# First-modulation stage: ordering among the PE column turns into PSUM bank 7, the DVE reads of them and the ACT consumer

A Trainium2 kernel in raw Bass, reviewed for correctness before it was run.

## The reference

~~~python
import jax, jax.numpy as jnp
from jax import lax
import numpy as np
D_MODEL = 2048
BATCH = 1
SEQ = 256
DEPTH = 1
CTX_LEN = 256
GRID_W = 64
N_BRANCH = 4
BRANCH_W = D_MODEL // N_BRANCH
GROUP_W = 128
N_GROUPS = BRANCH_W // GROUP_W
N_IN_SLICES = 8
IN_W = N_IN_SLICES * BRANCH_W
POOL_WINDOWS = (2, 4, 8, 16)
CHUNK = 128
CONV_W = 4
LRU_C = 8.0
NA_HEADS = N_GROUPS
NA_HEAD_DIM = GROUP_W
NA_WIN_R = 8
NA_WIN_C = 16
D_FF = -(-(8 * D_MODEL) // (3 * 256)) * 256
EPS = 1e-6
NEG_INF = -1e30
kernel_name = "hybrid_pool_sgu_rglru_natten_gated_merge"
def rms_norm(x, g):
    xf = x.astype(jnp.float32)
    y = xf * lax.rsqrt(jnp.mean(xf * xf, axis=-1, keepdims=True) + EPS)
    return (y * g.astype(jnp.float32)).astype(x.dtype)
def layer_norm(x, g):
    xf = x.astype(jnp.float32)
    xc = xf - jnp.mean(xf, axis=-1, keepdims=True)
    y = xc * lax.rsqrt(jnp.mean(xc * xc, axis=-1, keepdims=True) + EPS)
    return (y * g.astype(jnp.float32)).astype(x.dtype)
def adaln(cond, w_mod, b_mod):
    m = (jax.nn.silu(cond) @ w_mod + b_mod).reshape(cond.shape[:-1] + (6, D_MODEL))
    return tuple(jnp.expand_dims(m[..., i, :], -2) for i in range(6))
def modulate(xn, shift, scale):
    return xn * (1.0 + scale) + shift
def heads(z):
    return z.reshape(z.shape[0], z.shape[1], NA_HEADS, NA_HEAD_DIM)
def block_diag_linear(z, w, b):
    B, L, _ = z.shape
    y = jnp.einsum('blgc,gcd->blgd', z.reshape(B, L, N_GROUPS, GROUP_W), w)
    return y.reshape(B, L, BRANCH_W) + b
def pool_branch(z, w_pool, pool_scale):
    B, L, _ = z.shape
    zf = z.astype(jnp.float32)
    cs = jnp.concatenate([jnp.zeros((B, 1, BRANCH_W), jnp.float32), jnp.cumsum(zf, axis=1)], axis=1)
    t = jnp.arange(L)
    outs = []
    for gi, w in enumerate(POOL_WINDOWS):
        lo = jnp.clip(t - w // 2, 0, L)
        hi = jnp.clip(t + w // 2, 0, L)
        sl = slice(gi * GROUP_W, (gi + 1) * GROUP_W)
        csg = cs[..., sl]
        mean = (csg[:, hi] - csg[:, lo]) / (hi - lo).astype(jnp.float32)[None, :, None]
        outs.append(mean - zf[..., sl])
    pooled = jnp.concatenate(outs, axis=-1).astype(z.dtype)
    y = jnp.einsum('blgc,gcd->blgd', pooled.reshape(B, L, N_GROUPS, GROUP_W), w_pool)
    return y.reshape(B, L, BRANCH_W) * pool_scale
def spatial_gating(u, v, ln_g, w_sp, b_sp):
    B, L, _ = v.shape
    vn = layer_norm(v, ln_g).reshape(B, L // CHUNK, CHUNK, N_GROUPS, GROUP_W)
    mixed = jnp.einsum('gpq,bnqgc->bnpgc', w_sp, vn) + b_sp.T[None, None, :, :, None]
    return u * mixed.reshape(B, L, BRANCH_W)
def centred_depthwise_conv(z, w, b):
    L = z.shape[1]
    left = CONV_W // 2
    zp = jnp.pad(z, ((0, 0), (left, CONV_W - 1 - left), (0, 0)))
    out = zp[:, 0:L] * w[0] + b
    for k in range(1, CONV_W):
        out = out + zp[:, k:k + L] * w[k]
    return out
def _affine_combine(lhs, rhs):
    a_l, b_l = lhs
    a_r, b_r = rhs
    return a_l * a_r, a_r * b_l + b_r
def rg_lru(z, w_r, b_r, w_i, b_i, lam, h0, reverse):
    r = jax.nn.sigmoid(block_diag_linear(z, w_r, b_r).astype(jnp.float32))
    i = jax.nn.sigmoid(block_diag_linear(z, w_i, b_i).astype(jnp.float32))
    log_a = -LRU_C * r * jax.nn.softplus(-lam.astype(jnp.float32))
    a = jnp.exp(log_a)
    b = jnp.sqrt(-jnp.expm1(2.0 * log_a)) * (i * z.astype(jnp.float32))
    a_cum, b_cum = lax.associative_scan(_affine_combine, (a, b), axis=1, reverse=reverse)
    return a_cum * h0[:, None, :] + b_cum
def neighbourhood_attention(q, k, v, k_ctx, v_ctx, rpb):
    B, L, H, Dh = q.shape
    rows = L // GRID_W
    wr = min(NA_WIN_R, rows)
    r_idx = jnp.arange(rows)
    key_rows = jnp.clip(r_idx - wr // 2, 0, rows - wr)[:, None] + jnp.arange(wr)[None, :]
    col = jnp.arange(GRID_W)
    col_start = jnp.clip(col - NA_WIN_C // 2, 0, GRID_W - NA_WIN_C)
    col_ok = (col[None, :] >= col_start[:, None]) & (col[None, :] < col_start[:, None] + NA_WIN_C)
    qg = q.reshape(B, rows, GRID_W, H, Dh)
    kg = k.reshape(B, rows, GRID_W, H, Dh)[:, key_rows]
    vg = v.reshape(B, rows, GRID_W, H, Dh)[:, key_rows]
    scale = Dh ** -0.5
    s_loc = jnp.einsum('brqhd,brjkhd->brhqjk', qg, kg).astype(jnp.float32) * scale
    d_row = key_rows - r_idx[:, None] + (NA_WIN_R - 1)
    d_col = jnp.clip(col[None, :] - col[:, None] + (NA_WIN_C - 1), 0, 2 * NA_WIN_C - 2)
    bias = rpb[:, d_row[:, None, :, None], d_col[None, :, None, :]]
    s_loc = s_loc + jnp.moveaxis(bias, 0, 1)[None].astype(jnp.float32)
    s_loc = jnp.where(col_ok[:, None, :], s_loc, NEG_INF).reshape(B, rows, H, GRID_W, wr * GRID_W)
    s_ctx = jnp.einsum('brqhd,bkhd->brhqk', qg, k_ctx).astype(jnp.float32) * scale
    p = jax.nn.softmax(jnp.concatenate([s_loc, s_ctx], axis=-1), axis=-1).astype(q.dtype)
    p_loc = p[..., :wr * GRID_W].reshape(B, rows, H, GRID_W, wr, GRID_W)
    p_ctx = p[..., wr * GRID_W:]
    out = jnp.einsum('brhqjk,brjkhd->brqhd', p_loc, vg) + jnp.einsum('brhqk,bkhd->brqhd', p_ctx, v_ctx)
    return out.reshape(B, L, H * Dh)
def context_attention(q, k, v):
    B, C, H, Dh = q.shape
    s = jnp.einsum('bqhd,bkhd->bhqk', q, k).astype(jnp.float32) * (Dh ** -0.5)
    p = jax.nn.softmax(s, axis=-1).astype(q.dtype)
    return jnp.einsum('bhqk,bkhd->bqhd', p, v).reshape(B, C, H * Dh)
def merge_branches(h, ys, w_branch, w_gate, w_out):
    merged = jax.nn.sigmoid(h @ w_gate[:, 0]) * (ys[0] @ w_branch[0])
    for n in range(1, N_BRANCH):
        merged = merged + jax.nn.sigmoid(h @ w_gate[:, n]) * (ys[n] @ w_branch[n])
    return merged @ w_out
def swiglu(h, w_g, w_u, w_d):
    return (jax.nn.silu(h @ w_g) * (h @ w_u)) @ w_d
def setup_inputs(seed: int = 0) -> dict:
    key = jax.random.key(seed)
    ks = jax.random.split(key, 32)
    f32 = jnp.float32
    D = D_MODEL
    def nrm(k, shape, std):
        return jax.random.normal(k, shape, f32) * std
    a_c = jax.random.uniform(ks[21], (DEPTH, 2, BRANCH_W), f32, 0.9, 0.999)
    a_base = a_c ** (1.0 / LRU_C)
    return {
        "x": nrm(ks[0], (BATCH, SEQ, D), 1.0),
        "c": nrm(ks[1], (BATCH, D), 1.0),
        "ctx": nrm(ks[2], (BATCH, CTX_LEN, D), 1.0),
        "c_ctx": nrm(ks[3], (D,), 1.0),
        "w_mod": nrm(ks[4], (DEPTH, D, 6 * D), 0.5 * D ** -0.5),
        "b_mod": nrm(ks[5], (DEPTH, 6 * D), 0.02),
        "g_mix": 1.0 + nrm(ks[6], (DEPTH, D), 0.02),
        "g_ffn": 1.0 + nrm(ks[7], (DEPTH, D), 0.02),
        "g_final": 1.0 + nrm(ks[8], (D,), 0.02),
        "w_in": nrm(ks[9], (DEPTH, D, IN_W), D ** -0.5),
        "w_pool": nrm(ks[10], (DEPTH, N_GROUPS, GROUP_W, GROUP_W), GROUP_W ** -0.5),
        "pool_scale": 1.0 + nrm(ks[11], (DEPTH, BRANCH_W), 0.1),
        "gmlp_ln_g": 1.0 + nrm(ks[12], (DEPTH, BRANCH_W), 0.02),
        "w_sp": nrm(ks[13], (DEPTH, N_GROUPS, CHUNK, CHUNK), CHUNK ** -0.5),
        "b_sp": 1.0 + nrm(ks[14], (DEPTH, N_GROUPS, CHUNK), 0.1),
        "conv_w": nrm(ks[15], (DEPTH, CONV_W, BRANCH_W), CONV_W ** -0.5),
        "conv_b": nrm(ks[16], (DEPTH, BRANCH_W), 0.02),
        "w_rg": nrm(ks[17], (DEPTH, 2, N_GROUPS, GROUP_W, GROUP_W), GROUP_W ** -0.5),
        "b_rg": nrm(ks[18], (DEPTH, 2, BRANCH_W), 0.1),
        "w_ig": nrm(ks[19], (DEPTH, 2, N_GROUPS, GROUP_W, GROUP_W), GROUP_W ** -0.5),
        "b_ig": nrm(ks[20], (DEPTH, 2, BRANCH_W), 0.1),
        "lru_lam": jnp.log(a_base) - jnp.log1p(-a_base),
        "rpb": nrm(ks[22], (DEPTH, NA_HEADS, 2 * NA_WIN_R - 1, 2 * NA_WIN_C - 1), 0.1),
        "w_branch": nrm(ks[23], (DEPTH, N_BRANCH, BRANCH_W, D), BRANCH_W ** -0.5),
        "w_gate": nrm(ks[24], (DEPTH, D, N_BRANCH, D), D ** -0.5),
        "w_out": nrm(ks[25], (DEPTH, D, D), D ** -0.5),
        "w_ffn_gate": nrm(ks[26], (DEPTH, D, D_FF), D ** -0.5),
        "w_ffn_up": nrm(ks[27], (DEPTH, D, D_FF), D ** -0.5),
        "w_ffn_down": nrm(ks[28], (DEPTH, D_FF, D), D_FF ** -0.5),
    }
def reference(x, c, ctx, c_ctx, w_mod, b_mod, g_mix, g_ffn, g_final, w_in, w_pool, pool_scale,
              gmlp_ln_g, w_sp, b_sp, conv_w, conv_b, w_rg, b_rg, w_ig, b_ig, lru_lam, rpb,
              w_branch, w_gate, w_out, w_ffn_gate, w_ffn_up, w_ffn_down):
    B = x.shape[0]
    for l in range(DEPTH):
        last = l == DEPTH - 1
        sh1, sc1, gt1, sh2, sc2, gt2 = adaln(c, w_mod[l], b_mod[l])
        csh1, csc1, cgt1, csh2, csc2, cgt2 = adaln(c_ctx, w_mod[l], b_mod[l])
        hx = modulate(rms_norm(x, g_mix[l]), sh1, sc1)
        hc = modulate(rms_norm(ctx, g_mix[l]), csh1, csc1)
        x_pool, x_u, x_v, x_lru, x_lg, x_q, x_k, x_val = jnp.split(hx @ w_in[l], N_IN_SLICES, axis=-1)
        c_pool, c_u, c_v, c_lru, c_lg, c_q, c_k, c_val = jnp.split(hc @ w_in[l], N_IN_SLICES, axis=-1)
        k_ctx, v_ctx = heads(c_k), heads(c_val)
        c_conv = centred_depthwise_conv(c_lru, conv_w[l], conv_b[l])
        h_zero = jnp.zeros((B, BRANCH_W), jnp.float32)
        hc_f = rg_lru(c_conv, w_rg[l, 0], b_rg[l, 0], w_ig[l, 0], b_ig[l, 0], lru_lam[l, 0], h_zero, False)
        hc_b = rg_lru(c_conv, w_rg[l, 1], b_rg[l, 1], w_ig[l, 1], b_ig[l, 1], lru_lam[l, 1], h_zero, True)
        y_pool = pool_branch(x_pool, w_pool[l], pool_scale[l])
        y_sgu = spatial_gating(x_u, x_v, gmlp_ln_g[l], w_sp[l], b_sp[l])
        x_conv = centred_depthwise_conv(x_lru, conv_w[l], conv_b[l])
        hx_f = rg_lru(x_conv, w_rg[l, 0], b_rg[l, 0], w_ig[l, 0], b_ig[l, 0], lru_lam[l, 0], hc_f[:, -1], False)
        hx_b = rg_lru(x_conv, w_rg[l, 1], b_rg[l, 1], w_ig[l, 1], b_ig[l, 1], lru_lam[l, 1], hc_b[:, 0], True)
        y_lru = (hx_f + hx_b).astype(x.dtype) * jax.nn.gelu(x_lg)
        y_na = neighbourhood_attention(heads(x_q), heads(x_k), heads(x_val), k_ctx, v_ctx, rpb[l])
        x_mixed = x + gt1 * merge_branches(hx, [y_pool, y_sgu, y_lru, y_na], w_branch[l], w_gate[l], w_out[l])
        if not last:
            yc_pool = pool_branch(c_pool, w_pool[l], pool_scale[l])
            yc_sgu = spatial_gating(c_u, c_v, gmlp_ln_g[l], w_sp[l], b_sp[l])
            yc_lru = (hc_f + hc_b).astype(ctx.dtype) * jax.nn.gelu(c_lg)
            yc_na = context_attention(heads(c_q), k_ctx, v_ctx)
            ctx = ctx + cgt1 * merge_branches(hc, [yc_pool, yc_sgu, yc_lru, yc_na], w_branch[l], w_gate[l], w_out[l])
            hc2 = modulate(rms_norm(ctx, g_ffn[l]), csh2, csc2)
            ctx = ctx + cgt2 * swiglu(hc2, w_ffn_gate[l], w_ffn_up[l], w_ffn_down[l])
        hx2 = modulate(rms_norm(x_mixed, g_ffn[l]), sh2, sc2)
        x = x_mixed + gt2 * swiglu(hx2, w_ffn_gate[l], w_ffn_up[l], w_ffn_down[l])
    return rms_norm(x, g_final)
_drawn_inputs = setup_inputs
def setup_inputs(seed=0):
    import zlib
    import numpy as np
    out = dict(_drawn_inputs(seed))
    spreads = {}
    factors = {'g_mix': 5.79,
     'g_ffn': 33.597,
     'g_final': 23.021,
     'pool_scale': 14.576,
     'gmlp_ln_g': 67.16,
     'b_sp': 14.015,
     'b_rg': 23.971,
     'b_ig': 20.673,
     'rpb': 200.0,
     'conv_b': 10.387}
    for name, (base, spread) in spreads.items():
        noise = np.random.default_rng([zlib.crc32(name.encode()), seed]).standard_normal(out[name].shape)
        drawn = base * np.exp(spread * noise) if base else spread * noise
        out[name] = __import__('jax').numpy.asarray(drawn.astype(out[name].dtype))
    for name, factor in factors.items():
        out[name] = (out[name] * factor).astype(out[name].dtype)
    return out
~~~

## The kernel before

This version failed with a data race:

~~~text
PsumBankConflict: PSUM bank conflict (core 0): PE WRITE(ps) and the earlier DVE READ(ps) both use PSUM bank 7, partitions 0-31, and nothing orders them: the earlier instruction is DVE instruction #29 and engine PE is only synchronized with DVE instructions through #28. Two engines may not access one 2048-byte PSUM bank within the same 32-partition quadrant at the same time, reads included and whether or not their bytes overlap (here partitions 0-127 on DVE and 0-127 on PE): the bank is one single-ported RAM per partition and the hardware does not arbitrate. On trn2 the NEFF runs to completion and NRT reports TRAINIUM_NC_ERROR_TYPE_PSUM_COLLISION (NRT_EXEC_COMPLETED_WITH_ERR, code 1004), a colliding read can return corrupted data and a colliding Activation or DVE write is mostly dropped; measured for every pairing of a PE write, an Activation read or write and a DVE read or write in one block, clean across quadrants and across banks. Order the two with a semaphore wait, or put them on different banks. (neuron-cc's scheduler fences such pairs, in a pass concourse does not run; Tile serializes the accesses to each PSUM bank.)
Prior Instruction I-2753 : DVE TensorTensor wait:S[mod1_turned]>=1 out=[dt.float32@MC1_set+32:[[64, 128], [1, 8]]] in=[dt.float32@ps_set+3648:[[4096, 128], [1, 8]], dt.float32@PA_set+16:[[128, 128], [1, 4], [0, 2]]] op=AluOpType.add  update:S[dve_own]++1
[cut]
~~~

Parts that the change does not touch are left out, as marked.

~~~python
from contextlib import ExitStack
import numpy as np
import concourse.bass as bass
from concourse import mybir
F32 = mybir.dt.float32
F32R = mybir.dt.float32r
ALU = mybir.AluOpType
ACT = mybir.ActivationFunctionType
AX_X = mybir.AxisListType.X
P = 128
D = 2048
T = 256
KT = D // P
BW = 512
G4 = BW // P
NB = 4
DFF = 5632
FC = DFF // BW
RING = 4
PC = 2 * BW
GRID = 64
WIN_R, WIN_C = 8, 16
POOL_WINDOWS = (2, 4, 8, 16)
PAD = 8
ZW = T + 2 * PAD
CONV = 4
LW = T + CONV
EPS = 1e-6
MASKED = -1e30
NDR = 7
PITCH = 128
START = [("mod", 0, j) for j in range(16)]
# ... lines 33 to 38 left out
MOD_RING = 7
WIN0 = 0
MIX0 = WIN0 + 8 * 8
BLK = NB * 8 + NB * 2
# ... lines 43 to 47 left out
ENDING = [(FC - 2, 0), (FC - 2, 1), (FC - 1, 0), (FC - 1, 1), (FC - 2, 2), (FC - 1, 2), (FC - 2, 3), (FC - 1, 3)]
S_POOL, S_U, S_V, S_LRU, S_LG, S_Q, S_K, S_VAL = range(8)
WIN_ORDER = (S_K, S_VAL, S_Q, S_LRU, S_POOL, S_V, S_U, S_LG)
PA_BMOD, PA_GMIX, PA_GFFN = 0, 96, 112
PB_PS, PB_CW, PB_CB, PB_BR, PB_BI, PB_LAM = 0, 4, 20, 24, 32, 40
PB_N = 48
CST_MASK, CST_N = 128, 192
ATT_A, ATT_B = 32, 49
POOL_AT = (58, 60, 62, 64)
SMALL_MM = 67
MOD2_0, EARLY, MOD_TILES = 24, 3, 3 * KT
MOD_AT = [[t for t in range(MOD_TILES) if 2 + t * (BLK - 2) // MOD_TILES == w] for w in range(BLK)]
LRU_AT = (71, 77, 83, 88)
class Own:
# ... lines 62 to 67 left out
    def wait(self, back=0):
        n = self.n - back
        self.eng.wait_ge(self.sem, n if self.i is None else n + self.i * self.per)
    def enter(self, i, first, per):
        self.i, self.per, self.n0 = i, per, self.n
# ... lines 73 to 77 left out
def build(nc, x, c, ctx, c_ctx, w_mod, b_mod, g_mix, g_ffn, g_final, w_in, w_pool, pool_scale,
# ... lines 79 to 81 left out
    with ctxs:
        def sb(name, shape, dt=F32):
            return ctxs.enter_context(nc.sbuf_tensor(name, shape, dt))
        def sem(name):
            return ctxs.enter_context(nc.semaphore(name))
        RAW = sb("RAW", [P, RING, PC])
        HI = sb("HI", [P, RING, PC], F32R)
        LO = sb("LO", [P, RING, PC], F32R)
        H = sb("H", [P, 2, KT, 2, T], F32R)
        HX = H[:, 1, :, :, :]
        Y = H[:, 0, :, :, :]
        HID = H[:, 0, 0:G4, :, :]
        HIDL = H[:, 0, G4:2 * G4, :, :]
        SCF = sb("SCF", [P, 2, KT])
        CST = sb("CST", [P, CST_N])
        IDENT = CST[:, 0:P]
        PA = sb("PA", [P, P])
        PB = sb("PB", [P, PB_N])
# ... lines 100 to 103 left out
        EPSC = sb("EPSC", [P, 1])
        ST = sb("ST", [P, 64])
        LRC = sb("LRC", [P, 8, 8])
        MR = sb("MR", [P, 2, BW])
        ACCM = sb("ACCM", [P, 2, BW])
        ATT = sb("ATT", [P, 8704])
        XT = ATT[:, 0:8192].rearrange("p (s k t) -> p s k t", s=2, k=KT)
        PAROW = ATT[:, 8192:8320]
        PBROW = ATT[0:PB_N, 8320:8448]
        RP = ATT[0:NB * NDR, 8448:8576]
        KTT = ATT[:, 0:2048].rearrange("p (h t) -> p h t", h=G4)
        VAL = ATT[:, 2048:4096].rearrange("p (s n) -> p s n", s=4)
        QT = ATT[:, 4096:5120].rearrange("p (h t) -> p h t", h=G4)
        TB = ATT[:, 5120:6656].rearrange("p (h j n) -> p h j n", h=G4, j=6)
        PT = ATT[:, 6656:8704].rearrange("p (h j t) -> p h j t", h=2, j=4)
        S4 = ATT[:, 0:4096].rearrange("p (n e) -> p n e", n=NB)
        MG = ATT[:, 4096:8192].rearrange("p (f e) -> p f e", f=4)
        LT = ATT[:, 4096:8192].rearrange("p (u a e) -> p u a e", u=2, a=4)
        ACC = ATT[:, 0:4096].rearrange("p (n e) -> p n e", n=4)
        SG = ATT[:, 4096:5120]
        TG = ATT[:, 5120:6144]
        HD = ATT[:, 6144:7168]
        BR = sb("BR", [P, 12896])
        XTOK = BR[:, 0:8192].rearrange("p (s n) -> p s n", s=4)
        MROW = BR[:, 8192:9216]
        RAWX = BR[:, 9216:12288].rearrange("p (s e) -> p s e", s=3)
        CROW = BR[0:2 * KT, 8192:8320]
        SCP = BR[:, 12288:12800].rearrange("p (k n) -> p k n", k=KT)
        PICK = BR[:, 12800:12802]
        LP = BR[:, 0:2080].rearrange("p (g s w) -> p g s w", g=G4, s=2)
        LG = BR[:, 2080:3104]
        RC = BR[:, 2080:3104].rearrange("p (g t) -> p g t", g=G4)
        U = BR[:, 3104:4128].rearrange("p (g t) -> p g t", g=G4)
        V = BR[:, 4128:5152].rearrange("p (s n) -> p s n", s=2)
        ZP = BR[:, 5152:6240].rearrange("p (g w) -> p g w", g=G4)
        Z = BR[:, 6240:7264].rearrange("p (b e) -> p b e", b=2)
        YF = BR[:, 7264:8288].rearrange("p (g t) -> p g t", g=G4)
        PR = BR[:, 6240:8288].rearrange("p (u e) -> p u e", u=4)
        SW = BR[:, 8288:11360].rearrange("p (m n) -> p m n", m=24)
        WSPT = BR[:, 11360:11872].rearrange("p (g n) -> p g n", g=G4)
        LNG = BR[:, 11872:12384]
        BSP = BR[:, 12384:12896]
        HS = BR[:, 11360:11616]
        XM = BR[:, 0:4096].rearrange("p (s n) -> p s n", s=2)
        XMT = BR[:, 4096:8192].rearrange("p (k t) -> p k t", k=KT)
        DIAG = BR[:, 4096:6144].rearrange("p (k n) -> p k n", k=KT)
        ACCG = BR[:, 4096:6144].rearrange("p (m n) -> p m n", m=4)
        MR4 = BR[:, 8192:10240].rearrange("p (s e) -> p s e", s=4)
        ACCB = BR[:, 10368:11904].rearrange("p (s e) -> p s e", s=3)
        JUNK = ATT[:, 8192:8704]
        TMP = ATT[:, 7168:8192].rearrange("p (s n) -> p s n", s=2)
        DG = ATT[:, 7168:7424].rearrange("p (s n) -> p s n", s=2)
        GROW = (MR[:, 0, :], MR[:, 1, :], ACCM[:, 0, :], ACCM[:, 1, :])
        GROWS = (MR.rearrange("p s e -> p (s e)"), ACCM.rearrange("p s e -> p (s e)"))
        GFB = BR[:, 10368:12416]
        ONES = BR[:, 10240:10240 + P]
        OTOK = ATT[:, 0:4096].rearrange("p (n s e) -> p n s e", n=4, s=2)
        ps = ctxs.enter_context(nc.psum_tensor("ps", [P, 8, BW], F32))
# ... lines 162 to 169 left out
        toeplitz = nc.dram_tensor("toeplitz_rows", [NB * NDR * GRID * PITCH], F32, kind="Internal").ap()
# ... lines 171 to 177 left out
        S = {}
# ... lines 179 to 190 left out
        def _(sp):
# ... lines 192 to 211 left out
            for kind, q, j in START:
                if kind == "mod":
                    mod_piece(16 * q + j, v_mod, j % 8, (1 - j // 8) * D + q * BW)
                else:
                    key_piece(2 * q + j)
            sp.wait_ge(s("mod1_used"), 64)
# ... lines 218 to 267 left out
        def _(pool):
            rows = [(PAROW, 0, b_mod[0].rearrange("(a n) -> a n", n=P)),
                    (PAROW, PA_GMIX, g_mix[0].rearrange("(a n) -> a n", n=P)),
                    (PAROW, PA_GFFN, g_ffn[0].rearrange("(a n) -> a n", n=P)),
# ... lines 272 to 277 left out
]
            for dst, r0, src in rows:
                n = src.shape[0]
                pool.dma_start(dst[r0:r0 + n, :], src).then_inc(s("rows_in"), 16)
# ... lines 282 to 286 left out
            pool.dma_start(toeplitz.rearrange("(r c m) -> r c m", r=NB * NDR, c=GRID),
                           RP.unsqueeze(1).to_broadcast([NB * NDR, GRID, PITCH])).then_inc(s("toeplitz_out"), 16)
            pool.wait_ge(s("h_free"), 1)
            for i, (m0, src) in enumerate(((0, w_pool[0]), (4, w_sp[0]), (8, w_rg[0].rearrange("a g p n -> (a g) p n")),
                                           (16, w_ig[0].rearrange("a g p n -> (a g) p n")))):
                n = src.shape[0]
                pool.dma_start(SW[:, m0:m0 + n, :], src.rearrange("m p n -> p m n")).then_inc(s("small_in"), 16)
            pool.dma_start(LNG, gmlp_ln_g.to_broadcast([P, BW])).then_inc(s("small_in"), 16)
            pool.dma_start(BSP, b_sp.rearrange("a g n -> a (g n)").to_broadcast([P, BW])).then_inc(s("small_in"), 16)
            pool.dma_start(RC.rearrange("p g t -> p (g t)"), rc.rearrange("(a n) -> a n", a=1).to_broadcast([P, 4 * T]))\
                .then_inc(s("small_in"), 16)
            pool.wait_ge(s("toeplitz_out"), 16)
# ... lines 299 to 311 left out
            with pool.Fori(EARLY, 9) as g:
                mod_group(g, MR4, 4, "mod4_landed")
            for t in range(2):
                pool.dma_start(XM[:, t, :], x[0, t * P:(t + 1) * P, :]).then_inc(s("x_again"), 16)
            with pool.Fori(9, 16) as g:
                mod_group(g, MR4, 4, "mod4_landed")
            pool.wait_ge(s("mod_read"), 12)
            pool.dma_start(GFB, g_final.rearrange("(a n) -> a n", a=1).to_broadcast([P, D])).then_inc(s("gfb_in"), 16)
            pool.wait_ge(s("xm_new"), 4)
            for half in range(2):
                pool.dma_start(GROWS[half], b_mod[:, 5 * D + half * 2 * BW:5 * D + (half + 1) * 2 * BW].to_broadcast([P, 2 * BW]))\
                    .then_inc(s("bias_in"), 16)
        @block.scalar
        def _(act):
            own = Own(act, own_a)
            def key_high(p):
                act.wait_ge(keys_landed[p % 2], 16 * (p // 2 + 1))
                act.wait_ge(used, p + 1)
                act.activation(HI[:, p % RING, :], RAW[:, p % 2, :], ACT.Copy).then_inc(hi_done, 1)
            def high(base4, j):
                act.wait_ge(landed[j % RING], base4 * 16 + 16 * (j // 4 + 1 - 8 // RING))
                act.wait_ge(used, base4 * 4 + j + 1)
                act.activation(HI[:, j % RING, :], RAW[:, j % RING, :], ACT.Copy).then_inc(hi_done, 1)
            act.wait_ge(s("consts_set"), 1)
            act.wait_ge(s("c_turned"), 1)
            act.activation(ST[:, 16:48], ps[:, 6, 0:2 * KT], ACT.Sigmoid).then_inc(s("sigc"), 1)
            def input_context(q):
                act.wait_ge(s("mod1_ready"), q // 2 + 1)
                if q == 0:
                    act.wait_ge(s("xt_act"), 8)
                    act.wait_ge(s("xt_dve"), 8)
                for k in (2 * q, 2 * q + 1):
                    i = act.activation(XT[:, 0, k, :], XT[:, 0, k, :], ACT.Identity, scale=A1[:, k, 1:2], bias=MC1[:, k, 1:2])
                i.then_inc(s("hc_float"), 1)
            def input_high(q):
                act.wait_ge(s("hc_float"), q + 1)
                act.wait_ge(s("h_float"), q + 1)
                act.activation(H[:, :, 2 * q:2 * q + 2, 0, :], XT[:, :, 2 * q:2 * q + 2, :], ACT.Copy).then_inc(s("h_hi"), 1)
            for k in range(4):
                act.wait_ge(s(f"tokens{k}"), 16)
                act.activation(ATT[:, k * D:(k + 1) * D], XTOK[:, k, :], ACT.Square, accum_out=ST[:, k:k + 1])\
                    .then_inc(s("ssq"), 1)
            act.wait_ge(s("ssq"), 4)
            act.activation(ST[:, 4:8], ST[:, 0:4], ACT.Sqrt, bias=EPSC[:, 0:1], scale=1.0 / D).then_inc(s("rms"), 1)
            for b in range(0, 16, 2):
                act.wait_ge(s("x_turned"), b + 1)
                act.activation(XT[:, b // 8, b % 4 * 4:b % 4 * 4 + 4, b // 4 % 2 * P:b // 4 % 2 * P + P],
                               ps[:, b % 4, :].rearrange("p (k t) -> p k t", k=4), ACT.Copy).then_inc(s("xt_act"), 1)
            for q in range(4):
                for part in range(2):
                    act.wait_ge(s("mod1_used"), 16 * q + 8 * part + 8)
                    if q:
                        act.wait_ge(s("mod1_turned"), 2 * q - 1 + part)
                    act.activation(MROW[:, part * BW:(part + 1) * BW], ps[:, 4 + part, :], ACT.Copy).then_inc(s("mrow"), 1)
                for t in range(2):
                    input_context(2 * q + t)
# ... lines 368 to 370 left out
            def evac_win(n):
# ... lines 372 to 390 left out
                elif sl == S_U:
                    i = act.activation(flat(BR[:, 3104:4128]), pair(0), ACT.Copy)
                else:
                    act.wait_ge(s("pooled"), 1)
                    i = act.activation(flat(LG), pair(2), ACT.Copy)
# ... lines 396 to 405 left out
            def straight(w):
# ... lines 407 to 417 left out
                if w == 55:
                    act.wait_ge(s("v_stats"), 1)
                    act.activation(ST[:, 32:34], ST[:, 28:32].rearrange("p (t e) -> p t e", e=2)[:, :, 1], ACT.Sqrt,
                                   bias=EPSC[:, 0:1]).then_inc(s("v_std"), 1)
                for half, w0 in enumerate((ATT_A, ATT_B)):
                    if w == w0 + 4:
                        for u in range(4):
                            act.wait_ge(s("row_max"), 4 * half + u + 1)
                            act.activation(PR[:, u, :], ps[:, 4 + u, :], ACT.Exp, bias=ST[:, 8 + u:9 + u],
                                           accum_out=ST[:, 12 + u:13 + u]).then_inc(s("exps"), 1)
                    if w == w0 + 11:
# ... lines 429 to 450 left out
                for g in range(G4):
                    if w == LRU_AT[g] + 4:
                        for d in range(2):
                            n = 2 * g + d
                            act.wait_ge(s("lru_mm"), n + 1)
                            if g:
                                act.wait_ge(s("lru_scan"), 2 * g - 1 + d)
                            else:
                                act.wait_ge(s("att_out"), 4)
                            col = d * 4 + g
                            act.activation(LT[:, d, 0, :], ps[:, 4 + 2 * d, :], ACT.Sigmoid, bias=PB[:, PB_BR + col:PB_BR + col + 1]).then_inc(s("lru_r"), 1)
                            act.activation(LT[:, d, 1, :], ps[:, 5 + 2 * d, :], ACT.Sigmoid, bias=PB[:, PB_BI + col:PB_BI + col + 1]).then_inc(s("lru_i"), 1)
                    if w == LRU_AT[g] + 5:
                        for d in range(2):
# ... lines 465 to 523 left out
            act.wait_ge(s("sum_2"), 1)
            act.activation(ST[:, 24:26], ST[:, 24:26], ACT.Sqrt, bias=EPSC[:, 0:1], scale=1.0 / D).then_inc(s("rms2"), 1)
            for q in range(8):
                b = MG[:, q // 2, q % 2 * 512:q % 2 * 512 + 512]
                act.wait_ge(s("h2_scaled"), q + 1)
                for t in range(2):
                    k = 2 * q + t
                    i = act.activation(b[:, t * T:t * T + T], b[:, t * T:t * T + T], ACT.Identity, bias=MC2[:, KT + k:KT + k + 1])
                i.then_inc(s("h2_float"), 1)
                act.wait_ge(s("h2_float"), q + 1)
                act.activation(HX[:, 2 * q:2 * q + 2, 0, :], flat(b), ACT.Copy).then_inc(s("h2_hi"), 1)
                high(FFN0 // 4, q + 2)
            def ffn_gate(m, last):
                act.wait_ge(used, last + 1 + 4)
                if isinstance(m, int) and m == 0:
                    act.wait_ge(s("h2_lo"), 8)
                else:
                    act.wait_ge(s("ffn_gate_read"), m)
                act.activation(flat(SG), pair(0), ACT.Sigmoid).then_inc(s("ffn_sig"), 1)
# ... lines 543 to 572 left out
            act.wait_ge(s("sum_f"), 1)
            act.activation(ST[:, 10:12], ST[:, 8:10], ACT.Sqrt, bias=EPSC[:, 0:1], scale=1.0 / D).then_inc(s("rms3"), 1)
            act.wait_ge(s("rstd3"), 1)
            act.wait_ge(s("y_new"), 4)
# ... lines 577 to 580 left out
        def _(dve):
# ... lines 582 to 584 left out
                dve.wait_ge(hi_done, p + 1)
                tt(LO[:, p % RING, :], RAW[:, p % 2, :], HI[:, p % RING, :], ALU.subtract).then_inc(lo_done, 1)
            def low(p, j):
                dve.wait_ge(hi_done, p + 1)
                tt(LO[:, j % RING, :], RAW[:, j % RING, :], HI[:, j % RING, :], ALU.subtract).then_inc(lo_done, 1)
            dve.memset(EPSC[:, :], EPS).then_inc(lo_done, 1)
            dve.memset(ST[:, 57:58], 0.0).then_inc(lo_done, 1)
            dve.memset(ST[:, 55:56], 0.0).then_inc(s("mod_used"), 1)
            dve.memset(ST[:, 56:57], 0.0).then_inc(s("mod_used"), 1)
            dve.memset(ST[:, 48:49], 0.0).then_inc(lo_done, 1)
            dve.memset(ST[:, 49:50], 0.0).then_inc(lo_done, 1)
            dve.memset(RP, 0.0).then_inc(s("rp_zero"), 1)
            own.did(dve.memset(SCP, 0.0)); own.wait()
            dve.wait_ge(s("cst_in"), 16)
            own.did(dve.reduce_sum(PICK, IDENT.rearrange("p (g j) -> p j g", g=4)[:, 0:2, :], AX_X)); own.wait()
            dve.wait_ge(lo_done, 4)
            dve.memset(ST[:, 50:51], 0.0).then_inc(s("consts_set"), 1)
            dve.wait_ge(s("sigc"), 1)
            tt(SCF[:, :, :], ps[:, 6, 0:2 * KT].rearrange("p (w k) -> p w k", w=2),
               ST[:, 16:48].rearrange("p (w k) -> p w k", w=2), ALU.mult).then_inc(s("siluc"), 1)
            dve.wait_ge(s("siluc"), 1)
            dve.tensor_copy(SCP[:, :, 0:2], SCF[:, :, :].rearrange("p w k -> p k w")).then_inc(s("sc_set"), 1)
            def mod1_columns(q, part):
                dve.wait_ge(s("mod1_turned"), 2 * q + part + 1)
                rows = ps[:, 7, 64 + 16 * q + 8 * part:72 + 16 * q + 8 * part].rearrange("p (k w) -> p k w", w=2)
                k0 = (1 - part) * KT + 4 * q
                bias = PA[:, PA_BMOD + k0:PA_BMOD + k0 + 4]
                i = tt(MC1[:, k0:k0 + 4, :], rows, bias.unsqueeze(2).to_broadcast([P, 4, 2]), ALU.add)
                if part == 0:
                    own.did(i); own.wait()
                    own.did(stt(A1[:, 4 * q:4 * q + 4, :], MC1[:, k0:k0 + 4, :], 1.0,
                                PA[:, PA_GMIX + 4 * q:PA_GMIX + 4 * q + 4].unsqueeze(2).to_broadcast([P, 4, 2]), ALU.add, ALU.mult))
                    own.wait()
                else:
                    i.then_inc(s("mod1_ready"), 1)
                    dve.wait_ge(s("mod1_ready"), q + 1)
            def input_float(q):
                if q == 0:
                    dve.wait_ge(s("xt_act"), 8)
                    dve.wait_ge(s("xt_dve"), 8)
                for k in (2 * q, 2 * q + 1):
                    i = ts(XT[:, 1, k, :], XT[:, 1, k, :], A1[:, k, 0:1], MC1[:, k, 0:1], ALU.mult, ALU.add)
                i.then_inc(s("h_float"), 1)
            def input_low(q):
                dve.wait_ge(s("h_hi"), q + 1)
                tt(H[:, :, 2 * q:2 * q + 2, 1, :], XT[:, :, 2 * q:2 * q + 2, :], H[:, :, 2 * q:2 * q + 2, 0, :],
                   ALU.subtract).then_inc(s("h_lo"), 1)
            dve.wait_ge(s("rms"), 1)
            own.did(dve.reciprocal(ST[:, 4:8], ST[:, 4:8])); own.wait()
            for k in range(4):
                ts(XTOK[:, k, :], XTOK[:, k, :], ST[:, 4 + k:5 + k], None, ALU.mult).then_inc(s("rows_scaled"), 1)
            for b in range(1, 16, 2):
                dve.wait_ge(s("x_turned"), b + 1)
                dve.tensor_copy(XT[:, b // 8, b % 4 * 4:b % 4 * 4 + 4, b // 4 % 2 * P:b // 4 % 2 * P + P],
                                ps[:, b % 4, :].rearrange("p (k t) -> p k t", k=4)).then_inc(s("xt_dve"), 1)
            dve.wait_ge(s("params_turned"), 1)
            own.did(dve.tensor_copy(PA[:, :], ps[:, 6, 0:P]))
            own.did(dve.tensor_copy(PB[:, :], ps[:, 7, 0:PB_N]))
            own.wait()
            dve.memset(ST[:, 51:52], 0.0).then_inc(s("params"), 1)
            for q in range(4):
                for part in range(2):
                    mod1_columns(q, part)
                for t in range(2):
                    input_float(2 * q + t)
# ... lines 650 to 661 left out
            def mod_tile(g, k, acc):
                if isinstance(g, int) and g < EARLY:
                    src = MR[:, k % 2, :]
                    dve.wait_ge(s(f"mod_landed{k % 2}"), g * (KT // 2 * 16) + 16 * (k // 2 + 1))
                else:
                    src = MR4[:, k % 4, :]
                    dve.wait_ge(s(f"mod4_landed{k % 4}"), g * (KT // 4 * 16) + 16 * (k // 4 + 1 - EARLY * KT // 4))
                if k:
                    dve.wait_ge(s("mod_used"), g * KT + (k + 2))
                    i = stt(acc, src, SCF[:, 0, k:k + 1], acc, ALU.mult, ALU.add)
                else:
                    i = ts(acc, src, SCF[:, 0, k:k + 1], None, ALU.mult)
                i.then_inc(s("mod_used"), 1)
            def mod_columns(g, bank):
# ... lines 676 to 678 left out
                own.wait()
                tt(sums, sums, PA[:, bass.ds(g * 4 + 32, 4)], ALU.add).then_inc(s("mod_read"), 1)
            def straight(w):
                if MOD2_0 <= w < MOD2_0 + EARLY * KT:
# ... lines 683 to 685 left out
                if w == 20:
                    dve.wait_ge(s("explam"), 1)
                    own.did(ts(LRC[:, 2, :], LRC[:, 1, :], 2.0, None, ALU.add)); own.wait()
                    own.did(dve.reciprocal(LRC[:, 2, :], LRC[:, 2, :])); own.wait()
                    own.did(tt(LRC[:, 2, :], LRC[:, 2, :], LRC[:, 1, :], ALU.mult)); own.wait()
                    own.did(tt(LRC[:, 3, :], LRC[:, 2, :], LRC[:, 2, :], ALU.mult)); own.wait()
                    own.did(ts(LRC[:, 4, :], LRC[:, 3, :], 1.0 / 17, 1.0 / 15, ALU.mult, ALU.add)); own.wait()
                    for d in (13, 11, 9, 7, 5, 3, 1):
                        own.did(tt(LRC[:, 4, :], LRC[:, 4, :], LRC[:, 3, :], ALU.mult)); own.wait()
                        own.did(ts(LRC[:, 4, :], LRC[:, 4, :], 1.0 / d, None, ALU.add)); own.wait()
                    own.did(stt(LRC[:, 4, :], LRC[:, 4, :], 2.0, LRC[:, 2, :], ALU.mult, ALU.mult)); own.wait()
                    own.did(ts(LRC[:, 5, :], PB[:, PB_LAM:PB_LAM + 8], -1.0, 0.0, ALU.mult, ALU.max)); own.wait()
                    own.did(tt(LRC[:, 5, :], LRC[:, 5, :], LRC[:, 4, :], ALU.add)); own.wait()
                    own.did(ts(LRC[:, 6, :], LRC[:, 5, :], 4.0, None, ALU.mult))
                    own.did(ts(LRC[:, 7, :], LRC[:, 5, :], -8.0, None, ALU.mult))
                if w == 26:
                    dve.wait_ge(s("tb_in"), 16 * 8)
                    tt(TB.rearrange("p h j n -> p (h j) n"), TB.rearrange("p h j n -> p (h j) n"),
                       CST[:, CST_MASK:CST_MASK + GRID].unsqueeze(1).to_broadcast([P, 24, GRID]), ALU.add).then_inc(s("tb"), 1)
                for half, w0 in enumerate((ATT_A, ATT_B)):
                    if w == w0 + 4:
# ... lines 707 to 738 left out
                if w in POOL_AT:
# ... lines 740 to 744 left out
                    cur, nxt = Z[:, 0, :], Z[:, 1, :]
                    own.did(tt(cur[:, 1:ZW], ZP[:, g, 0:ZW - 1], ZP[:, g, 1:ZW], ALU.add)); own.wait()
                    a, b, step = 1, ZW, 1
                    while 2 * step < win:
                        own.did(tt(nxt[:, a + step:b - step], cur[:, a:b - 2 * step], cur[:, a + 2 * step:b], ALU.add)); own.wait()
                        a, b, step, cur, nxt = a + step, b - step, 2 * step, nxt, cur
                    own.did(tt(YF[:, g, :], cur[:, PAD:PAD + T], RC[:, g, :], ALU.mult)); own.wait()
                    if g == G4 - 1:
                        tt(YF, YF, ZP[:, :, PAD:PAD + T], ALU.subtract).then_inc(s("pooled"), 1)
                if w == 69:
# ... lines 755 to 757 left out
                    own.did(tt(g3, LG, LG, ALU.mult)); own.wait()
                    own.did(ts(g3, g3, 0.044715, 1.0, ALU.mult, ALU.add)); own.wait()
                    tt(g3, g3, LG, ALU.mult).then_inc(s("gelu_arg"), 1)
                if w == 72:
# ... lines 762 to 781 left out
                for g in range(G4):
                    if w == LRU_AT[g] + 6:
                        z = Z[:, g % 2, :]
                        for d in range(2):
                            n = 2 * g + d
                            R, I, TH, EA = (LT[:, d, k, :] for k in range(4))
                            dve.wait_ge(s("lru_i"), n + 1)
                            own.did(tt(I, I, z, ALU.mult))
                            dve.wait_ge(s("lru_e"), n + 1)
                            own.did(stt(TH, EA, 1.0, TH, ALU.add, ALU.mult)); own.wait()
                            stt(TH, EA, 1.0, TH, ALU.add, ALU.mult).then_inc(s("lru_w"), 1)
                    if w == LRU_AT[g] + 8:
                        for d in range(2):
                            n = 2 * g + d
                            R, I, TH, EA = (LT[:, d, k, :] for k in range(4))
                            dve.wait_ge(s("lru_s"), n + 1)
                            own.did(tt(I, TH, I, ALU.mult)); own.wait()
                            if d == 0:
                                dve.tensor_tensor_scan(R, EA, I, 0.0, ALU.mult, ALU.add).then_inc(s("lru_scan"), 1)
                            else:
                                own.did(dve.tensor_tensor_scan(R[:, 0:T][:, ::-1], EA[:, 0:T][:, ::-1], I[:, 0:T][:, ::-1],
                                                               0.0, ALU.mult, ALU.add))
                                own.wait()
                                dve.tensor_tensor_scan(R[:, T:2 * T][:, ::-1], EA[:, T:2 * T][:, ::-1], I[:, T:2 * T][:, ::-1],
                                                       R[:, 0:1], ALU.mult, ALU.add).then_inc(s("lru_scan"), 1)
                        dve.wait_ge(s("lru_scan"), 2 * g + 2)
                        if g:
                            dve.wait_ge(s("lru_lo"), g)
                        own.did(tt(HS, LT[:, 0, 0, T:2 * T], LT[:, 1, 0, T:2 * T], ALU.add)); own.wait()
                        tt(HS, HS, LG[:, g * T:g * T + T], ALU.mult).then_inc(s("lru_float"), 1)
                    if w == LRU_AT[g] + 10:
# ... lines 813 to 829 left out
            def merge(f, n, b):
# ... lines 831 to 837 left out
                else:
                    tt(flat(S4[:, n, :]), pair(b), flat(S4[:, n, :]), ALU.mult).then_inc(s("merge_read"), 1)
                    dve.wait_ge(s("merge_read"), f * 4 + (n + 1))
                    dve.wait_ge(s("merge_add"), f * 4 + n)
                    tt(m, m, flat(S4[:, n, :]), ALU.add).then_inc(s("merge_add"), 1)
            for w in range(8, 104):
                low(WIN0 + w, w % 4)
# ... lines 845 to 871 left out
            def a2():
                dve.wait_ge(s("mod_read"), 12)
                stt(A2[:, :], MC2[:, 2 * KT:3 * KT], 1.0, PA[:, PA_GFFN:PA_GFFN + KT], ALU.add, ALU.mult).then_inc(s("a2"), 1)
            def gate1_spread():
                dve.wait_ge(s("mod_read"), 4)
                tt(DIAG, IDENT.unsqueeze(1).to_broadcast([P, KT, P]), MC2[:, 0:KT].unsqueeze(2).to_broadcast([P, KT, P]),
                   ALU.mult).then_inc(s("gate1_diag"), 1)
            def residual(n):
# ... lines 880 to 882 left out
                dve.wait_ge(used, OUT0 + 8 * n + 8 + 4)
                own.did(tt(TMP, pair(2 * (n % 2)), GROW[n].unsqueeze(1).to_broadcast([P, 2, BW]), ALU.mult)); own.wait()
                xm = XM[:, :, n * BW:(n + 1) * BW]
                tt(xm, xm, TMP, ALU.add).then_inc(s("xm_new"), 1)
            merge(3, 2, 0)
            merged_low(0)
# ... lines 889 to 918 left out
            RSTD = ps[:, 4, 0:T]
# ... lines 920 to 943 left out
            def down(m, n, last):
                dve.wait_ge(used, last + 1 + 4)
                dve.wait_ge(s("down_read"), m * 4 + (n + 1))
                tt(flat(ACC[:, n, :]), pair(4 + 2 * (n % 2)), flat(ACC[:, n, :]), ALU.add).then_inc(s("down_read"), 1)
            for w in range(9, 16):
                low(FFN0 + w, w)
# ... lines 950 to 976 left out
            def final_add(n):
                acc = ACC[:, n, :].rearrange("p (s e) -> p s e", s=2)
                xm = XM[:, :, n * BW:(n + 1) * BW]
                own.did(tt(acc, acc, GROW[n].unsqueeze(1).to_broadcast([P, 2, BW]), ALU.mult)); own.wait()
                own.did(tt(xm, xm, acc, ALU.add)); own.wait()
            def final_down(n):
                dve.wait_ge(used, PRE0 + 16 + 2 * ENDING.index((FC - 1, n)) + 2 + 4)
                xm = XM[:, :, n * BW:(n + 1) * BW]
                own.did(tt(TMP, pair(4 + 2 * (n % 2)), GROW[n].unsqueeze(1).to_broadcast([P, 2, BW]), ALU.mult)); own.wait()
                tt(xm, xm, TMP, ALU.add).then_inc(s("xf_new"), 1)
                dve.wait_ge(s("xf_new"), n + 1)
                tt(OTOK[:, n, :, :], xm, GFB[:, n * BW:(n + 1) * BW].unsqueeze(1).to_broadcast([P, 2, BW]), ALU.mult)\
                    .then_inc(s("y_new"), 1)
            for w in range(32):
# ... lines 991 to 1027 left out
        def _(pe):
# ... lines 1029 to 1038 left out
            def weights(j, t, f):
                a = slice(t * BW + f * P, t * BW + f * P + P)
                return HI[:, j % RING, a], LO[:, j % RING, a]
            def piece(p, j, moving, outs, k0, first, last):
                ready(p)
                for t in range(2):
                    xh, xl = moving(k0 + t)
                    for f in range(4):
                        o, opens = outs(f)
                        i = rows3(o, *weights(j, t, f), xh, xl, first and t == 0 and opens, last and t == 1)
                i.then_inc(used, 1)
            def piece_rows(p, j, lhs, outs, k0, first, last):
                ready(p)
                for t in range(2):
                    wh, wl = HI[:, j % RING, t * BW:(t + 1) * BW], LO[:, j % RING, t * BW:(t + 1) * BW]
                    for q, o in enumerate(outs):
                        xh, xl = lhs(k0 + t, q)
                        mm(o, xh, wh, start=first and t == 0, stop=False, skip_group_check=True)
                        mm(o, xh, wl, start=False, stop=False, skip_group_check=True)
# ... lines 1058 to 1075 left out
            def params_turn():
                pe.wait_ge(s("rows_in"), 16 * 9)
                pe.wait_ge(s("siluc"), 1)
                turn(ps[:, 6, 0:P], PAROW)
                turn(ps[:, 7, 0:PB_N], PBROW).then_inc(s("params_turned"), 1)
            def rows_turn(b):
                pe.wait_ge(s("rows_scaled"), b // 4 + 1)
                if b >= 4:
                    pe.wait_ge(s("xt_dve" if b % 2 else "xt_act"), b // 2 - 1)
                for k in range(4):
                    kk = b % 4 * 4 + k
                    m = turn(ps[:, b % 4, k * P:k * P + P], XTOK[:, b // 4, kk * P:kk * P + P], start=k == 0)
                m.then_inc(s("x_turned"), 1)
            def mod_pair(q, i):
                part, p = i // 4, 16 * q + 2 * i
                for p1 in (p, p + 1):
                    pe.wait_ge(mod1_landed[p1 % MOD_RING], 16 * (p1 // MOD_RING + 1))
                if q and i % 4 == 0:
                    pe.wait_ge(s("mrow"), 2 * q - 1 + part)
                for g in range(4):
                    k = 4 * (i % 4) + g
                    m = mm(ps[32 * g:32 * g + 32, 4 + part, :], SCP[:, k, :], mod_raw(p + g // 2)[:, g % 2 * BW:(g % 2 + 1) * BW],
                           start=i % 4 == 0, stop=i % 4 == 3, skip_group_check=True, tile_position=(0, 32 * g))
                m.then_inc(s("mod1_used"), 2)
            def mod1_turn(q, part):
                pe.wait_ge(s("mrow"), 2 * q + part + 1)
                pe.wait_ge(s("params"), 1)
                for k in range(4):
                    c = 64 + 16 * q + 8 * part + 2 * k
                    m = mm(ps[:, 7, c:c + 2], MROW[:, part * BW + k * P:part * BW + (k + 1) * P], PICK,
                           start=True, stop=True, skip_group_check=True)
                m.then_inc(s("mod1_turned"), 1)
            def keys(q):
                for j in range(2):
                    p, k0 = 2 * q + j, 4 * q + 2 * j
                    pe.wait_ge(s("h_lo"), p + 1)
                    ready(p)
                    for t in range(2):
                        for f in range(4):
                            i = rows3(ps[:, f, :], *weights(p, t, f), *both(k0 + t), p + t == 0, p == 7 and t == 1)
                            if t == 1 and f == 3:
                                i.then_inc(used, 1)
                            yield
            pe.wait_ge(s("sc_set"), 1)
            for i in range(8):
                mod_pair(0, i)
                if 1 <= i < 5:
                    for b in range(4):
                        rows_turn(4 * (i - 1) + b)
                if i == 5:
                    params_turn()
                if i == 6:
                    mod1_turn(0, 0)
            for q in range(1, 4):
                work = keys(q - 1)
# ... lines 1131 to 1212 left out
            for n, sl in enumerate(WIN_ORDER):
# ... lines 1214 to 1221 left out
                for j in range(8):
                    p = WIN0 + 8 * n + j
                    k0, first, last = 2 * j, j == 0, j == 7
                    if sl == S_LRU:
                        piece(p, j, both, banks(4), k0, first, last)
                    elif sl == S_VAL:
                        piece_rows(p, j, turned_tokens, [ps[:, 4 + q, :] for q in range(4)], k0, first, last)
                    elif sl == S_V:
                        piece_rows(p, j, lambda k, q: turned_tokens(k, 2 + q), [ps[:, 2 + q, :] for q in range(2)], k0, first, last)
                    else:
                        piece(p, j, only_x, halves(2 if sl == S_LG else 0), k0, first, last)
# ... lines 1233 to 1251 left out
            for n in range(NB):
                pe.wait_ge(s(y_ready[n]), 1 if n == 1 else 4)
                if n < 2:
                    pe.wait_ge(s("gate_read"), 3 + n)
# ... lines 1256 to 1372 left out
_INS = ['x', 'c', 'ctx', 'c_ctx', 'w_mod', 'b_mod', 'g_mix', 'g_ffn', 'g_final', 'w_in', 'w_pool', 'pool_scale',
        'gmlp_ln_g', 'w_sp', 'b_sp', 'conv_w', 'conv_b', 'w_rg', 'b_rg', 'w_ig', 'b_ig', 'lru_lam', 'rpb',
        'w_branch', 'w_gate', 'w_out', 'w_ffn_gate', 'w_ffn_up', 'w_ffn_down']
def shape_constants():
# ... lines 1377 to 1381 left out
    cst[:, CST_MASK:CST_MASK + GRID] = np.tile(np.where(ok, 0.0, MASKED), (2, 1))
# ... lines 1383 to 1385 left out
def kernel(**inputs):
# ... lines 1387 to 1391 left out
    for name, a in [(n, inputs[n]) for n in _INS] + [("cst", cst), ("rc", rc)]:
        a = np.ascontiguousarray(a)
        arrays[f"in_{name}"] = a
        args.append(nc.dram_tensor(f"in_{name}", a.shape, mybir.dt.from_np(a.dtype), kind="ExternalInput").ap())
    args.append(nc.dram_tensor("out_0", (1, T, D), F32, kind="ExternalOutput").ap())
# ... lines 1397 to 1400 left out
~~~

## The change

The shift and scale rows of the first modulation are turned into columns in PSUM bank 7, eight columns per turn. DVE then adds the bias and builds `MC1` and `A1`. The change gives every one of these bias-add reads of bank 7 a count on one semaphore, `mod1_read`, and makes each later PE turn wait until the previous read is finished. The same count replaces `mod1_ready` for ACT, which waits until both halves of a quarter are in, and it also serves as DVE's own wait before `MC1` is used.

~~~diff
--- before.py
+++ after.py
@@ -335,9 +335,9 @@
             act.wait_ge(s("consts_set"), 1)
             act.wait_ge(s("c_turned"), 1)
             act.activation(ST[:, 16:48], ps[:, 6, 0:2 * KT], ACT.Sigmoid).then_inc(s("sigc"), 1)
             def input_context(q):
-                act.wait_ge(s("mod1_ready"), q // 2 + 1)
+                act.wait_ge(s("mod1_read"), 2 * (q // 2) + 2)
                 if q == 0:
                     act.wait_ge(s("xt_act"), 8)
                     act.wait_ge(s("xt_dve"), 8)
                 for k in (2 * q, 2 * q + 1):
@@ -608,17 +608,14 @@
                 dve.wait_ge(s("mod1_turned"), 2 * q + part + 1)
                 rows = ps[:, 7, 64 + 16 * q + 8 * part:72 + 16 * q + 8 * part].rearrange("p (k w) -> p k w", w=2)
                 k0 = (1 - part) * KT + 4 * q
                 bias = PA[:, PA_BMOD + k0:PA_BMOD + k0 + 4]
-                i = tt(MC1[:, k0:k0 + 4, :], rows, bias.unsqueeze(2).to_broadcast([P, 4, 2]), ALU.add)
+                tt(MC1[:, k0:k0 + 4, :], rows, bias.unsqueeze(2).to_broadcast([P, 4, 2]), ALU.add).then_inc(s("mod1_read"), 1)
+                dve.wait_ge(s("mod1_read"), 2 * q + part + 1)
                 if part == 0:
-                    own.did(i); own.wait()
                     own.did(stt(A1[:, 4 * q:4 * q + 4, :], MC1[:, k0:k0 + 4, :], 1.0,
                                 PA[:, PA_GMIX + 4 * q:PA_GMIX + 4 * q + 4].unsqueeze(2).to_broadcast([P, 4, 2]), ALU.add, ALU.mult))
                     own.wait()
-                else:
-                    i.then_inc(s("mod1_ready"), 1)
-                    dve.wait_ge(s("mod1_ready"), q + 1)
             def input_float(q):
                 if q == 0:
                     dve.wait_ge(s("xt_act"), 8)
                     dve.wait_ge(s("xt_dve"), 8)
@@ -1099,8 +1096,10 @@
                 m.then_inc(s("mod1_used"), 2)
             def mod1_turn(q, part):
                 pe.wait_ge(s("mrow"), 2 * q + part + 1)
                 pe.wait_ge(s("params"), 1)
+                if q + part:
+                    pe.wait_ge(s("mod1_read"), 2 * q + part)
                 for k in range(4):
                     c = 64 + 16 * q + 8 * part + 2 * k
                     m = mm(ps[:, 7, c:c + 2], MROW[:, part * BW + k * P:part * BW + (k + 1) * P], PICK,
                            start=True, stop=True, skip_group_check=True)
~~~

## The check

The check is the build for the chip, then a run in the instruction-level simulator with its race detector on. The run must end, and the outputs must be finite and agree with the reference within bounds. The ways it can end:

A. it passes
B. a data race: two accesses to the same memory (SBUF, PSUM or DRAM) that nothing orders, a PSUM bank conflict among them
C. a semaphore race: a wait that different increments can meet, or an increment or clear that is not ordered with a wait and can change what the wait sees
D. deadlock or hang: instructions wait on each other for ever, whether the build finds the cycle, the simulator stops, or the run times out
E. NaN or inf turns up in an output or on the way
F. wrong values: finite, but they differ from the reference by more than the check allows
G. a read of memory that was never written or still holds another tile's data, or an access out of bounds
H. the build refuses the kernel: no space, an operand or instruction that the hardware rules do not allow, or a check of the builder such as low-precision accumulation
I. the chip stops the program with an error

## The review, before the run

**Bank 7, PE write against DVE read.** This is the reported fault, and the pair is still in the same bank and the same quadrants. The Trainium skill's PSUM page makes such a pair illegal even when the columns differ, so the disjoint `c = 64 + 16 * q + 8 * part + 2 * k` does not help by itself.
- Turn number n = 2q+part now has `pe.wait_ge(s("mod1_read"), 2 * q + part)`. Read number n-1 brings the count to n, so turn 1 waits for 1 and turn 7 waits for 7.
- Turn 0 has no such wait. It follows `pe.wait_ge(s("params"), 1)`, which comes after DVE's `PB` copy out of bank 7 and its `own.wait()`.
- In the other direction, `dve.wait_ge(s("mod1_turned"), 2 * q + part + 1)` is unchanged.

**After the eighth read.** The next visible PE write to bank 7 is `S_VAL`'s `ps[:, 4 + q, :]`. `keys(3)` comes before it and waits for `h_lo` 7 and 8. Those increments follow DVE's wait for `mod1_read` 8, so the read is ordered.

**Counts.** `mod1_read` has one source, the bias-add in `mod1_columns`: 4 x 2 = 8 increments, each followed by a DVE wait. No two increments can race to satisfy one wait. `input_context(2q+t)` waits for 2q+2, which is 2, 4, 6 and 8.

**`A1` towards ACT.** `A1` is written in part 0 and closed by `own.wait()`. Part 1's add is issued after that, and its increment brings the count to 2q+2. ACT therefore sees `A1` and both halves of `MC1`.

**DVE read-after-write on `MC1`.** The `own.did(i); own.wait()` pair is replaced by a wait on `mod1_read`, which is still a completion semaphore. `Own` counts as it goes, so one `did` fewer per quarter shifts no visible number.

**Deadlock.** The genuinely new edge is turn (q,1) waiting for read (q,0).
- Read (q,0) needs turn (q,0), which is earlier on PE. It also needs DVE to finish quarter q-1, which depends on ACT's high parts.
- Turn (q,0) already waits for `mrow` 2q+1. ACT issues that copy after `input_context` of quarter q-1, so the edge from read (q-1,1) to turn (q,0) already existed.
- For q = 0, read (0,0) needs only turn (0,0) and the parameters.
- A key piece p needs `used` p+1. With the four-count offset seen in other waits, piece 4 needs piece 0, which `keys(0)` consumes in the q = 1 loop.
- No cycle shows in the visible code.

**Banks 4 and 5.** `mod_pair(q, 0)` waits for `mrow` 2q-1 and `mod_pair(q, 4)` waits for 2q. These are exactly the ACT reads of the previous quarter.

**`MROW`.** ACT waits for `mod1_turned` 2q-1+part before it overwrites a half, which is the PE turn that read that half.

**Accumulation.** The four column tiles sit in separate quadrants, each opened at `i%4 == 0`. Clearing is per bank and quadrant, so they do not disturb each other. Each turn opens and closes its own columns, and the cleared bits leave earlier data intact. Keys accumulate in banks 0 to 3.

**Indices and values.**
- `k = 4 * (i % 4) + g` agrees with piece `p + g // 2` and half `g % 2`.
- `PICK` sums partitions 32g+j, so the four partial sums combine correctly.
- Part 0 loads offset D, the scale, and writes `k0 = KT + 4q`. Part 1 loads the shift.
- `MROW` rows beyond the two used per quadrant are zero from `memset(SCP, 0.0)`.

**Shared memory.** `BSP` overlaps `SCP` and `PICK`. Its DMA waits for `h_free`, whose producer is not shown. TB's place in the XT region suggests that it follows the last input subtraction, which would also follow turn (3,1).

**Least trust.** The code that remains unverified is everything after turn (0,1), because the earlier run stopped there. The PE interleave for q = 1 to 3 and the SP ring waits are left out. A leftover wait on `mod1_ready` in a hidden line would hang, but none is visible.

Chances: A 0.71, B 0.11, C 0.03, D 0.06, E 0.01, F 0.05, G 0.01, H 0.01, I 0.01.

Forecast: A

## The result

The version passed the check.

## Why

The failed run fixes the starting point. Its tool text shows the DVE read `in=[dt.float32@ps_set+3648...]` behind `wait:S[mod1_turned]>=1`. Offset 3648 is 7 * 512 + 64, so this is the bias-add of q = 0, part 0 in bank 7. Its only increment was `update:S[dve_own]++1`, and no PE wait printed for the turns looks at that semaphore. The text of the PE write is cut. In the order of turns, the next one is (0,1).

**Which turns lacked an edge.** Before the change, turn (q,0) with q above 0 was already ordered. PE waited for `mrow` 2q+1, and ACT made that copy after `input_context` of the previous quarter, which waited for `mod1_ready` q. Turn (q,1) was not ordered by any printed wait. Its `mrow` copy waits only for PE's own counts, and part 0 of the read raised nothing PE watched.

**The new edge.** `pe.wait_ge(s("mod1_read"), 2 * q + part)` stands before the four matmuls. At (0,1) it asks for 1, which the read of (0,0) gives. At (3,1) it asks for 7. The increment sits on the reading instruction itself, so it marks the read as finished. Turn (0,0) is covered by `params`, which DVE raises after `own.wait()` on the copies out of banks 6 and 7.

Two slips would have broken this:
- Waiting for one less leaves the reported conflict at (0,1), because the wait is then for 0.
- Waiting for one more hangs. In PE order the wait comes first, then the matmul that raises `mod1_turned`. In DVE order the wait for that `mod1_turned` comes before the read that raises `mod1_read`. PE would wait for a read that waits for PE's own later matmul.

**ACT.** `input_context` now waits for `2 * (q // 2) + 2`, that is 2, 4, 6, 8, each for two calls. `A1` is written after read 2q+1 and closed by `own.wait()`. Read 2q+2 is issued afterwards, so its count covers `A1` and both halves of `MC1`. Keeping the old number `q // 2 + 1` would release ACT at count 1 in the first quarter. The shift might not yet be written and `A1` might not be finished.

**DVE's own dependency.** `dve.wait_ge(s("mod1_read"), 2 * q + part + 1)` now guards `MC1` before the `stt` in part 0 and before `input_float` after part 1. The Trainium skill's page "VectorE: DVE Perf Modes" says that back-to-back DVE instructions do not make a read after a write safe. Without this line both readers would be exposed.

**One producer.** Only the bias-add raises `mod1_read`, eight times, and DVE waits after each. A count of n can only mean the first n reads.

**No cycle.** Each new PE wait points to an earlier turn's read, and that read does not need the waiting turn. The pass agrees.

The evidence leaves some things open. No run with the PE wait alone, or with the other edits alone, is shown. Whether the later (q,1) turns would also have been reported is not shown: the printed message names one conflict. The pass covers the left-out lines only as a whole.

## On a chip

No chip run is shown. The PSUM page in the Trainium skill rests the collision rule on trn2 measurements per bank and quadrant, and the code now orders these accesses with semaphores on the instructions themselves. Whether chip timing and the activation tables keep the outputs within the bounds is not run.

## The review in hindsight

The forecast was right. The deciding step was to count the new wait turn by turn ("Read number n-1 brings the count to n, so turn 1 waits for 1 and turn 7 waits for 7") and then to ask whether that edge could close a cycle. The review saw that the genuinely new edge is turn (q,1) after read (q,0), and that turn (q,0) was already ordered through ACT. This matches the single conflict in the tool text.

It also checked the changed ACT number against the order of the `A1` write and the second bias-add. That is where replacing `mod1_ready` could have gone wrong without any bank conflict.

One small gap is in the shared memory check. `SCP` occupies columns 12288 to 12800 of `BR`. `LNG` ends at 12384, so it overlaps `SCP` too, yet the review names only `BSP`. Both DMAs stand behind the same `h_free` wait, so the conclusion does not change.

## What to carry to other kernels

When two engines take turns in one PSUM bank, check both directions: the reader waits for the write, and the next write waits for the reader, even where the columns are disjoint. Check each trip separately, because an indirect path through a third engine may order some trips and leave others open. When a semaphore changes from one count per group to one per part, recompute every wait on it, and confirm that its increment comes after the completed write of everything the waiter will read.
